# A change to a kernel

A Trainium2 kernel in Tile. Each change is traced through the code before it is run; then its result is given, and at the end why.

## The inputs

From the reference program:

~~~python
D_MODEL = 1024
BATCH = 1
SEQ = 1024
DEPTH = 2
DEC_BATCH = 8
DEC_SEQ = 8
PAST_LEN = 8192
PAGE_SIZE = 128
GLA_HEADS = 4
GLA_DK = D_MODEL // 2
GLA_DV = D_MODEL
GLA_DK_HEAD = GLA_DK // GLA_HEADS
GLA_DV_HEAD = GLA_DV // GLA_HEADS
GATE_RANK = 16
GATE_TAU = 16.0
GLA_CHUNK = 64
WINDOWS = (128, 512, 2048)
DILATIONS = (1, 4, 16)
N_GROUPS = 3
HEAD_DIM = 64
HEADS_PER_GROUP = D_MODEL // HEAD_DIM
KV_HEADS = 4
Q_PER_KV = HEADS_PER_GROUP // KV_HEADS
Q_BLOCK = 128
N_BUCKETS = 32
MAX_EXACT = 16
MAX_DISTANCE = 2048
D_FF = -(-8 * D_MODEL // (3 * 256)) * 256
EPS = 1e-6
kernel_name = 'yoco_gla_dilated_swa_decode_step'
_drawn_inputs = setup_inputs
def setup_inputs(seed: int = 0) -> dict:
    key = jax.random.key(seed)
    ks = jax.random.split(key, 20)
    n_a = DEPTH // 2
    n_b = DEPTH - n_a
    f32 = jnp.float32
    nrm = lambda k, shp, sc: jax.random.normal(k, shp, f32) * sc
    x_prompt = nrm(ks[0], (BATCH, SEQ, D_MODEL), 1.0)
    x_sample = nrm(ks[1], (DEC_BATCH, DEC_SEQ, D_MODEL), 1.0)
    state_gla = nrm(ks[2], (n_a, DEC_BATCH, GLA_HEADS, GLA_DK_HEAD, GLA_DV_HEAD), 0.5)
    cache_win1 = nrm(ks[3], (DEC_BATCH, min(WINDOWS[0], PAST_LEN), 2, KV_HEADS, HEAD_DIM), 1.0)
    cache_win2 = nrm(ks[4], (DEC_BATCH, min(WINDOWS[1], PAST_LEN), 2, KV_HEADS, HEAD_DIM), 1.0)
    cache_win3 = nrm(ks[5], (DEC_BATCH, min(WINDOWS[2], PAST_LEN), 2, KV_HEADS, HEAD_DIM), 1.0)
    norm_g = 1.0 + nrm(ks[6], (DEPTH, 4, D_MODEL), 0.02)
    w_in_a = nrm(ks[7], (n_a, D_MODEL, 2 * GLA_DK + 2 * GLA_DV + GATE_RANK), D_MODEL ** -0.5)
    w_a2 = nrm(ks[8], (n_a, GATE_RANK, GLA_DK), GATE_RANK ** -0.5)
    b_a = nrm(ks[9], (n_a, GLA_DK), 0.1)
    g_onorm = 1.0 + nrm(ks[10], (n_a, GLA_DV_HEAD), 0.02)
    w_o_a = nrm(ks[11], (n_a, GLA_DV, D_MODEL), GLA_DV ** -0.5)
    g_kv = 1.0 + nrm(ks[12], (D_MODEL,), 0.02)
    w_kv = nrm(ks[13], (D_MODEL, N_GROUPS * 2 * KV_HEADS * HEAD_DIM), D_MODEL ** -0.5)
    w_q_b = nrm(ks[14], (n_b, D_MODEL, N_GROUPS * HEADS_PER_GROUP * HEAD_DIM), D_MODEL ** -0.5)
    w_o_b = nrm(ks[15], (n_b, HEADS_PER_GROUP * HEAD_DIM, D_MODEL), (HEADS_PER_GROUP * HEAD_DIM) ** -0.5)
    rel_bias = nrm(ks[16], (N_BUCKETS, N_GROUPS * HEADS_PER_GROUP), 0.1)
    w_gate_up = nrm(ks[17], (DEPTH, D_MODEL, 2 * D_FF), D_MODEL ** -0.5)
    w_down = nrm(ks[18], (DEPTH, D_FF, D_MODEL), D_FF ** -0.5)
    return {'x_prompt': x_prompt, 'x_sample': x_sample, 'state_gla': state_gla,
            'cache_win1': cache_win1, 'cache_win2': cache_win2, 'cache_win3': cache_win3,
            'norm_g': norm_g, 'w_in_a': w_in_a, 'w_a2': w_a2, 'b_a': b_a, 'g_onorm': g_onorm,
            'w_o_a': w_o_a, 'g_kv': g_kv, 'w_kv': w_kv, 'w_q_b': w_q_b, 'w_o_b': w_o_b,
            'rel_bias': rel_bias, 'w_gate_up': w_gate_up, 'w_down': w_down}
def setup_inputs(seed=0):
    import zlib
    import numpy as np
    out = dict(_drawn_inputs(seed))
    spreads = {}
    factors = {'g_kv': 2.885}
    for name, (base, spread) in spreads.items():
        noise = np.random.default_rng([zlib.crc32(name.encode()), seed]).standard_normal(out[name].shape)
        drawn = base * np.exp(spread * noise) if base else spread * noise
        out[name] = __import__('jax').numpy.asarray(drawn.astype(out[name].dtype))
    for name, factor in factors.items():
        out[name] = (out[name] * factor).astype(out[name].dtype)
    return out
~~~

## The kernel

This version passes the check below. Parts that the changes do not touch are left out, as marked.

~~~python
from contextlib import ExitStack
import concourse.bass as bass
import concourse.tile as tile
from concourse import mybir
from concourse._compat import with_exitstack
F32 = mybir.dt.float32
F32R = mybir.dt.float32r
U8 = mybir.dt.uint8
AF = mybir.ActivationFunctionType
ALU = mybir.AluOpType
P = 128
D = 1024
KD = 8
SEQ = 1024
NB = 8
NS = 8
TOK = SEQ + NB * NS
EPS = 1e-6
CH = [(0, 384), (384, 384), (768, 320)]
TT = [[0, 128, 256], [0, 128, 256], [0, 128, 192]]
DFF = 2816
NHC = DFF // P
QSCALE = 128 ** -0.5
LEVELS = [64, 32, 16, 8, 4, 2, 1]
DIL = [1, 4, 16]
WIN = [128, 512, 2048]
NEG = -1e30
ORDER = [2, 1, 0]
LEAD = 10
EARLY = 4
MRATE = 0.65
ML = 0.65
AHEAD = 1
LATE = 1
FIRST = 5
OUTAT = 0
SUMS = 4
ORD = 1
BQ = "sync"
BO = "sync"
BT = 0
BD = 0
LASTSQ = 0
FTAG = ["aux"] * 3 + ["mm"] * 3
NEWY = 1
TICK = 4
FF = (2, 0)
SMC = 15
OSQ = (0, 0, 0)
HIF = 0
CPF = 0
GATES = 1
BANKS = dict(gq=["mm"], qk=["aux"], kpp=["nrm"], pp=["nrm", "mx"], po=["mx"], sa=["aux"], spp=["aux"], spo=["aux"], mpo=["aux"])
CLASSES = [1, 4, 8]
class Weights:
    def __init__(self, k, ahead=2):
        self.k, self.ahead = k, ahead
        self.plan, self.made, self.at = [], [], 0
    def add(self, src, shape, gain=None, cols=None):
        self.plan.append((src, shape, gain, cols))
        return len(self.plan) - 1
    def _make(self):
        k, nc = self.k, self.k.nc
        src, (a, b), gain, cols = self.plan[len(self.made)]
        n = len(self.made)
        st = k.base.tile([P, D], F32, name=f"ws{n}", tag="ws", bufs=k.nws)
        h = k.base.tile([P, D], F32R, name=f"wh{n}", tag="wh", bufs=k.nw)
        l = k.base.tile([P, D], F32R, name=f"wl{n}", tag="wl", bufs=k.nw)
        v = [t[:, :a * b].rearrange("p (a b) -> p a b", b=b) for t in (st, h, l)]
        w = b if cols is None else cols
        with k.tc.high_priority() if n > FIRST else ExitStack():
# ... lines 72 to 76 left out
            if cols is not None:
                zero = k.zeros.to_broadcast([P, a, b - w])
                nc.vector.tensor_copy(v[1][:, :, w:], zero)
                nc.vector.tensor_copy(v[2][:, :, w:], zero)
# ... lines 81 to 83 left out
            else:
                for i in range(a):
                    g = gain(i)
                    nc.scalar.activation(v[1][:, i], v[0][:, i], AF.Copy, scale=g)
                    nc.vector.scalar_tensor_tensor(
                        out=v[2][:, i], in0=v[0][:, i], scalar=g, in1=v[1][:, i].bitcast(F32),
                        op0=ALU.mult, op1=ALU.subtract)
        self.made.append((v[1], v[2]))
    def get(self, n):
        while len(self.made) <= min(n + self.ahead, len(self.plan) - 1):
            self._make()
        return self.made[n]
class Kern:
    def __init__(self, ctx, tc, ins, outs, dbg):
        self.ctx, self.tc, self.nc = ctx, tc, tc.nc
        self.i, self.o, self.dbg = ins, outs, dbg
        self.nws, self.nw = 2, 8
        self.three, self.free, self.turn = True, False, 0
        self.pace = None
        self.n = 0
    def nm(self, s):
        self.n += 1
        return f"{s}_{self.n}"
    def ps(self, tag):
        if tag == "mm" and self.three:
            self.turn = (self.turn + 1) % 3
            tag = "mx" if self.turn == 2 else "mm"
        if tag in BANKS:
            ring = BANKS[tag]
            self.turn += 1
            tag = ring[self.turn % len(ring)]
        return self.psum.tile([P, 512], F32, name=self.nm(tag), tag=tag, bufs={"mm": 2, "mx": 1, "aux": 4, "nrm": 1}[tag])
    def U(self, c, dt=F32R):
        n = CH[c][1]
        t = "U" if n == 384 else "U2"
        return self.base.tile([P, n], dt, name=self.nm("u"), tag=t, bufs=32 if n == 384 else 16)
    def Y(self, c, full=False):
        n = 384 if full else CH[c][1]
        t = "Y" if n == 384 else "Y2"
        return self.pool.tile([P, n], F32, name=self.nm("y"), tag=t, bufs=self.bufs[t])
    def T(self, dt=F32):
        return self.pool.tile([P, 384], dt, name=self.nm("t"), tag="T", bufs=self.bufs["T"])
    def H(self, dt=F32):
        return self.pool.tile([P, 384], dt, name=self.nm("h"), tag="H", bufs=self.bufs["H"])
    def small(self, w=4):
        return self.base.tile([P, 8], F32, name=self.nm("s"), tag="small", bufs=9)[:, :w]
    def mmc(self, chain, *args, **kw):
        m = self.nc.tensor.matmul(*args, **kw)
        if chain:
            self.after(m, chain[-1])
        chain.append(m.ins.name)
    def after(self, m, name):
        self.tc.add_manual_dep(
            m.ins, name, mybir.DependencyInfo(mybir.DependencyClass.NoSync, mybir.DependencyReason.DATA), reason="order")
    def mm3(self, out, w, x, start, stop):
        mm = self.nc.tensor.matmul
        m = mm(out, lhsT=w[0], rhs=x[0], start=start, stop=False)
        if self.pace and start is not None:
            self.after(m, self.pace)
        mm(out, lhsT=w[0], rhs=x[1], start=False, stop=False)
        mm(out, lhsT=w[1], rhs=x[0], start=False, stop=stop)
    def gemm(self, *args, **kw):
        for _ in self.gemm_steps(*args, **kw):
            pass
    def gemm_steps(self, ps, unit, u, c, n0, n=P, kk=None):
        nt = CH[c][1]
        w = self.W.get(unit)
        for k in range(KD):
            self.mm3(ps[:, :nt], (w[0][:, k, n0:n0 + n], w[1][:, k, n0:n0 + n]),
                     (u[k][c][0][:, :nt], u[k][c][1][:, :nt]), k == 0, k == KD - 1)
            yield
    def squares(self, sqs, src, n, k, own=None):
        nc = self.nc
        t = own or self.T()
        nc.scalar.activation(t[:, :n], src, AF.Square)
        if k % SUMS:
            nc.vector.tensor_add(sqs[-1][:, :n], sqs[-1][:, :n], t[:, :n])
        else:
            sqs.append(t)
    def rstd_col(self, acc, c, width, p):
        nc = self.nc
        accs = acc if isinstance(acc, list) else [acc]
        for x, a in enumerate(accs):
            for j, t0 in enumerate(TT[c]):
                nc.tensor.matmul(p[:, 384 + j:385 + j], lhsT=a[:, t0:t0 + P], rhs=self.ones,
                                 start=x == 0 and j == 0, stop=x == len(accs) - 1 and j == 2)
        ms, r = self.small(3), self.small(3)
        nc.vector.tensor_scalar(ms, p[:, 384:387], 1.0 / width, EPS, ALU.mult, ALU.add)
        nc.gpsimd.tensor_tensor(out=r, in0=ms, in1=self.mhalf[:, :3], op=ALU.pow)
        return r
    def rstd(self, acc, c, width):
        p = self.ps("nrm")
        r = self.rstd_col(acc, c, width, p)
        for j, t0 in enumerate(TT[c]):
            self.nc.tensor.transpose(p[:, t0:t0 + P], r[:, j:j + 1].to_broadcast([P, P]), self.ident)
        return p
    def split_u(self, src, c):
        nc, n = self.nc, CH[c][1]
        h, l = self.U(c), self.U(c)
        nc.scalar.activation(h, src[:, :n], AF.Copy)
        nc.vector.tensor_sub(l, src[:, :n], h.bitcast(F32))
        return h, l
    def prenorm(self, u, hs, acc, c, g, rb=None):
        nc, n = self.nc, CH[c][1]
        rb = rb or self.rstd(acc, c, D)
        for k in range(KD):
            t = self.T()
            if g is None:
                nc.vector.tensor_mul(t[:, :n], hs[k][:, :n], rb[:, :n])
            else:
                nc.vector.scalar_tensor_tensor(
                    out=t[:, :n], in0=hs[k][:, :n], scalar=self.gain(g, k), in1=rb[:, :n],
                    op0=ALU.mult, op1=ALU.mult)
            u[k][c] = self.split_u(t, c)
    def gain(self, row, k):
        return self.gains[:, row * KD + k:row * KD + k + 1]
    def residual(self, c, own=False):
        hs = []
        for k in range(KD):
            t = self.H()[:, :CH[c][1]] if own else self.U(c, F32)
            self.nc.sync.dma_start(out=t, in_=self.hT[c][k])
            hs.append(t)
        return hs
    def postnorm(self, ys, acc, c, g, hs, keep):
        nc, n = self.nc, CH[c][1]
        rb = self.rstd(acc, c, D)
        sq = []
        for k in range(KD):
            x = y = ys[k][:, :n]
            if not keep and c < 2 and NEWY:
                ys[k] = self.Y(c)
                y = ys[k][:, :n]
            nc.vector.scalar_tensor_tensor(out=y, in0=x, scalar=self.gain(g, k), in1=rb[:, :n], op0=ALU.mult, op1=ALU.mult)
            add = nc.vector if k in (1, 3, 5, 7) else nc.gpsimd
            add.tensor_add(y, y, hs[k])
            self.squares(sq, y, n, k)
            if keep:
                nc.sync.dma_start(out=self.hT[c][k], in_=y)
        return sq
    def setup(self):
        nc, tc, ctx = self.nc, self.tc, self.ctx
        self.base = ctx.enter_context(tc.tile_pool(name="base", bufs=1))
        self.psum = ctx.enter_context(tc.tile_pool(name="psum", bufs=1, space=bass.MemoryType.PSUM))
        b = self.base
        self.ident = b.tile([P, P], F32, name="ident")
        nc.sync.dma_start(out=self.ident, in_=self.i["c_ident"])
        self.mask8 = b.tile([P, NB], F32, name="mask8")
        self.ones = b.tile([P, 1], F32, name="ones")
        nc.vector.memset(self.ones, 1.0)
        self.mhalf = b.tile([P, 4], F32, name="mhalf")
        nc.vector.memset(self.mhalf, -0.5)
        self.zeros = b.tile([P, 1, 1], F32, name="zeros")
        nc.vector.memset(self.zeros, 0.0)
        self.hT = [[tc.dram_tile([P, n], F32, name=f"hT{c}_{k}") for k in range(KD)] for c, (_, n) in enumerate(CH)]
        self.oT = [[tc.dram_tile([P, n], F32, name=f"oT{c}_{k}") for k in range(KD)] for c, (_, n) in enumerate(CH)]
        self.bT = [[tc.dram_tile([P, n], F32, name=f"bT{h}_{c}") for c, (_, n) in enumerate(CH)] for h in range(4)]
        self.bs = []
        self.rT = [[tc.dram_tile([P, n], F32, name=f"rT{c}_{k}") for k in range(KD)] for c, (_, n) in enumerate(CH)]
        dt = tc.dram_tile
        self.hr = [[dt([P, D], F32, name=f"hr{c}_{j}") for j in range(3)] for c in range(3)]
        self.kvs = [dt([SEQ, 512], F32, name=f"kvs{g}") for g in range(3)]
        self.kvn = [dt([NB * NS, 512], F32, name=f"kvn{g}") for g in range(3)]
        self.ext = [dt([16, 384], F32, name=f"ext{g}") for g in range(6)]
        self.og = [[dt([2, P, SEQ], F32, name=f"og{g}_{c}") for c in range(4)] for g in range(3)]
        self.sts = [[dt([SEQ, 8], F32, name=f"sts{g}_{c}") for c in range(4)] for g in range(3)]
        self.qs = [[dt([4, 64, 64], F32, name=f"qs{g}_{c}") for c in range(4)] for g in range(3)]
        self.os = [dt([P, NB * P], F32, name=f"os{g}") for g in range(3)]
        self.sml = b.tile([P, 3, 2, NB], F32, name="sml")
        self.gains = b.tile([P, 78], F32, name="gains")
        self.W = Weights(self)
        self.shifts = self.cache_shifts()
        W, i = self.W, self.i
        def col(src, n0, n=P):
            return W.add(src[:, n0:n0 + n].rearrange("(k p) n -> p k n", p=P), (KD, P), cols=None if n == P else n)
        def col4(src, k0, n0, gain=None):
            return W.add(src[k0 * P:(k0 + 4) * P, n0:n0 + 256].rearrange("(k p) n -> p k n", p=P), (4, 256), gain)
        def col2(src, k0, n0, gain=None):
            return W.add(src[k0 * P:(k0 + 2) * P, n0:n0 + 512].rearrange("(k p) n -> p k n", p=P), (2, 512), gain)
        def row(src, k):
            return W.add(src[k * P:(k + 1) * P, :].rearrange("p (a n) -> p a n", a=1), (1, D))
        w_in = i["w_in_a"][0]
        self.u_a = col(w_in, 3072, 16)
        self.u_q, self.u_k, self.u_v = [0] * 4, [0] * 4, [0] * 4
        for h in range(4):
            self.u_q[h] = col(w_in, h * P)
            self.u_k[h] = col(w_in, 512 + h * P)
            self.u_v[h] = [col4(w_in, k0, 1024 + h * 256) for k0 in (0, 4)]
        self.u_r = [col(w_in, 2048 + m * P) for m in range(8)]
        self.u_g, self.u_u, self.u_d = [0, 0], [0, 0], [0, 0]
        self.ffn_units(0, col, row)
        gkv = lambda k0: (lambda j: self.gain(8, k0 + j))
        gq = lambda k0: (lambda j: self.gain(4, k0 + j))
        self.u_kv = [[col2(i["w_kv"], k0, g * 512, gkv(k0)) for k0 in (0, 2, 4, 6)] for g in range(3)]
        self.u_cq = {}
        for g in ORDER:
# ... lines 279 to 282 left out
    def ffn_units(self, l, col, row):
        i = self.i
        if l == 0:
            self.u_o = [col(i["w_o_a"][0], m * P) for m in range(8)]
        gu, dn = i["w_gate_up"][l], i["w_down"][l]
        self.u_g[l], self.u_u[l], self.u_d[l] = [0] * NHC, [0] * NHC, [0] * NHC
        for m in range(NHC // 2):
            for c in (2 * m, 2 * m + 1):
                self.u_g[l][c] = col(gu, c * P)
                self.u_u[l][c] = col(gu, DFF + c * P)
            for c in (2 * m, 2 * m + 1):
                self.u_d[l][c] = row(dn, c)
    def params(self):
        nc = self.nc
        st = self.H()
        nc.scalar.dma_start(out=st[0:64, :P], in_=self.i["norm_g"].rearrange("l f (k p) -> (l f k) p", p=P))
        nc.scalar.dma_start(out=st[64:72, :P], in_=self.i["g_kv"].rearrange("(k p) -> k p", p=P))
        nc.scalar.dma_start(out=st[72:76, :P], in_=self.i["b_a"].rearrange("o (k p) -> (o k) p", p=P))
        nc.scalar.dma_start(out=st[76:78, :P], in_=self.i["g_onorm"].rearrange("o (k p) -> (o k) p", p=P))
        pt = self.ps("aux")
        nc.tensor.transpose(pt[:, :78], st[0:78, :P], self.ident[0:78, 0:78])
        nc.scalar.activation(self.gains, pt[:, :78], AF.Copy)
    def params2(self):
        nc = self.nc
        self.lmask = self.pool.tile([P, 6, P], U8, name="lmask")
        for x in range(2):
            lm = self.H()
            nc.scalar.dma_start(out=lm, in_=self.i["c_lmask"][:, x * 384:(x + 1) * 384])
            nc.vector.tensor_copy(self.lmask[:, 3 * x:3 * x + 3].rearrange("p l i -> p (l i)"), lm)
        self.wa2 = [self.H(), self.H()]
        for c in range(3):
            for e in range(2):
                nc.scalar.dma_start(out=self.wa2[e][32 * c:32 * c + 16, :256], in_=self.i["w_a2"][0][:, e * 256:(e + 1) * 256])
        nc.sync.dma_start(out=self.mask8, in_=self.i["c_mask8"])
    def bias_rows(self):
        nc = self.nc
        rb = self.H()
        nc.scalar.dma_start(out=rb[0:32, :48], in_=self.i["rel_bias"])
        nc.vector.memset(rb[32:33, :48], NEG)
        ohs = []
        for x in range(6):
            ohs.append(self.H())
            getattr(nc, BQ).dma_start(out=ohs[x][0:33], in_=self.i["c_onehot"][x])
        for x in range(6):
            g, oh = x % 3, ohs[x]
            pb = self.ps("aux")
            nc.tensor.matmul(pb[0:16, :384], lhsT=rb[0:33, g * 16:(g + 1) * 16], rhs=oh[0:33], start=True, stop=True)
            t = self.T() if BT else self.H()
            if BD:
# ... lines 332 to 335 left out
    def cache_shifts(self):
        res = []
        for g, parts in ((2, 8), (1, 2), (0, 1)):
            n = (WIN[g] - NS) // parts
            for b in range(NB):
                to = self.o[7 + g][b].rearrange("w k c d -> w (k c d)")
                src = self.i[f"cache_win{g + 1}"][b].rearrange("w k c d -> w (k c d)")
                res += [(to[x * n:(x + 1) * n], src[NS + x * n:NS + (x + 1) * n]) for x in range(parts)]
        return res
    def load_x(self, c):
        nc, t0 = self.nc, CH[c][0]
        xs, parts = [], []
        for j in range(3):
            if c == 2 and j == 2:
                src, r = self.i["x_sample"].rearrange("b s d -> (b s) d"), 64
            else:
                src, r = self.i["x_prompt"][0, t0 + j * P:t0 + (j + 1) * P], P
            views = []
            if c == 0:
                row = self.wslot("wl" if (j + c) % 2 else "wh")
                nc.sync.dma_start(out=row, in_=src)
            for x, n0 in enumerate(range(0, D, 384)):
                w = min(384, D - n0)
                if c == 0:
# ... lines 360 to 367 left out
    def x_norm(self, c, parts):
        nc = self.nc
        sums = self.base.tile([P, 9], F32, name=self.nm("xq"))
        for r, w, v, x in parts:
            nc.scalar.activation(self.T()[0:r, :w], v, AF.Square, accum_out=sums[0:r, x:x + 1])
        ms, r = self.small(3), self.small(3)
        if c == 2:
            nc.vector.memset(sums[64:128, 6:9], 1.0)
        nc.vector.tensor_reduce(out=ms, in_=sums.rearrange("p (j x) -> p j x", x=3), op=ALU.add, axis=mybir.AxisListType.X)
        nc.vector.tensor_scalar(ms, ms, 1.0 / D, EPS, ALU.mult, ALU.add)
        nc.gpsimd.tensor_tensor(out=r, in0=ms, in1=self.mhalf[:, :3], op=ALU.pow)
        return r
    def turn_x(self, c, xs):
# ... lines 381 to 384 left out
        for k in range(KD):
            pt = self.ps("aux")
            for j in range(3):
                m = 64 if (c == 2 and j == 2) else P
                nc.tensor.transpose(pt[:, j * P:j * P + m], xs[j][k], self.ident[0:m, 0:m])
            h = self.Y(c)
            nc.vector.tensor_copy(h[:, :n], pt[:, :n])
            nc.sync.dma_start(out=self.hT[c][k], in_=h[:, :n])
            hs.append(h)
        p = self.ps("nrm")
        for j in range(3):
            m = 64 if (c == 2 and j == 2) else P
            nc.tensor.transpose(p[:, j * P:j * P + m], r[0:m, j:j + 1].to_broadcast([m, P]), self.ident[0:m, 0:m])
        return hs, p
    def evac(self, ps, c, scale=None):
        nc, n = self.nc, CH[c][1]
        t = self.Y(c)
        with self.tc.high_priority():
            nc.scalar.activation(t[:, :n], ps[:, :n], AF.Copy, scale=1.0 if scale is None else scale)
        return t
    def proj_v(self, u, h, c, vs):
        nc, n = self.nc, CH[c][1]
        vs += [self.Y(c, full=True) for _ in range(2)]
        wv = [self.W.get(x) for x in self.u_v[h]]
        for j, t0 in enumerate(TT[c]):
            ps = self.ps("mm")
            for k in range(KD):
                w = wv[k // 4]
                self.mm3(ps[:, :256], (u[k][c][0][:, t0:t0 + P], u[k][c][1][:, t0:t0 + P]),
                         (w[0][:, k % 4], w[1][:, k % 4]), k == 0, k == KD - 1)
                yield
# ... lines 416 to 418 left out
    def gates(self, h, cs):
        nc = self.nc
        tm = []
        for c in cs:
            n = CH[c][1]
            pz = self.ps("aux")
            nc.tensor.matmul(pz[:, :n], lhsT=self.wa2[h // 2][32 * c:32 * c + 16, h % 2 * P:(h % 2 + 1) * P],
                             rhs=self.aT[32 * c:32 * c + 16, :n], start=True, stop=True)
            t, m = self.T(), self.T()
            ba = self.gains[:, 72 + h:73 + h]
            nc.scalar.activation(t[:, :n], pz[:, :n], AF.Abs, bias=ba)
            nc.vector.tensor_scalar(m[:, :n], pz[:, :n], ba, 0.0, ALU.add, ALU.min)
            x = nc.scalar.activation(t[:, :n], t[:, :n], AF.Exp, scale=-1.0)
            tm.append((t, m))
        last = x.ins.name
        for c, (t, m) in zip(cs, tm):
# ... lines 435 to 440 left out
            for s0, w in segs:
                nc.vector.tensor_tensor_scan(out=b[:, s0:s0 + w], data0=m[:, s0:s0 + w], data1=t[:, s0:s0 + w],
                                             initial=0.0, op0=ALU.add, op1=ALU.subtract)
            if h:
                nc.sync.dma_start(out=self.bT[h][c], in_=b[:, :n])
            else:
                self.bs.append(b)
    def gate(self, h, c):
        if h == 0:
            return self.bs[c]
        b = self.Y(c)
        self.nc.sync.dma_start(out=b[:, :CH[c][1]], in_=self.bT[h][c])
        return b
    def gla(self, h, c, q, k, b, vs, S, more, side, rate):
# ... lines 455 to 457 left out
        nt = npr // P
        mm = nc.tensor.matmul
        att = self.H()
        av = att[:, :npr].rearrange("p (j i) -> p j i", i=P)
        s0, s1 = 256, 320
        def prods(a, bq, small):
            pl = self.ps("aux")
            for j in range(nt):
                mm(pl[:, j * P:(j + 1) * P], lhsT=a[:, j * P:(j + 1) * P], rhs=bq[:, j * P:(j + 1) * P], start=True, stop=True)
            if sample and small:
                mm(pl[:, s0:s1], lhsT=a[:, 192:320], rhs=bq[:, s0:s1], start=True, stop=True)
            return pl
        pl = prods(k, q, True)
        nc.vector.tensor_mul(av, pl[:, :npr].rearrange("p (j i) -> p j i", i=P),
                             self.ident.unsqueeze(1).to_broadcast([P, nt, P]))
        if sample:
            nc.vector.tensor_mul(att[64:128, s0:s1], pl[64:128, s0:s1], self.ident[64:128, 64:128])
        for li, s in enumerate(LEVELS):
            if li == OUTAT:
                self.gla_out()
            w = n if (sample and s <= 4) else npr
            f = self.T()
            def vw(t):
                return t[:, :w].rearrange("p (g e s) -> p g e s", e=2, s=s)
            fv, bv, qv, kv = vw(f), vw(b), vw(q), vw(k)
            ng = w // (2 * s)
            ref = bv[:, :, 0, s - 1:s].to_broadcast([P, ng, s])
            nc.vector.tensor_sub(fv[:, :, 0, :], ref, bv[:, :, 0, :])
            nc.vector.tensor_sub(fv[:, :, 1, :], bv[:, :, 1, :], ref)
            nc.scalar.activation(f[:, :w], f[:, :w], AF.Exp, scale=1.0 / 16)
            nc.vector.tensor_mul(fv[:, :, 0, :], fv[:, :, 0, :], kv[:, :, 0, :])
            nc.vector.tensor_mul(fv[:, :, 1, :], fv[:, :, 1, :], qv[:, :, 1, :])
# ... lines 490 to 495 left out
            else:
                pl = prods(f, f, s <= 4)
                msk = self.lmask[:, li - 1]
                nc.vector.copy_predicated(av, msk.unsqueeze(1).to_broadcast([P, nt, P]),
                                          pl[:, :npr].rearrange("p (j i) -> p j i", i=P))
                if sample and s <= 4:
                    nc.vector.copy_predicated(att[64:128, s0:s1], msk[64:128, 64:128], pl[64:128, s0:s1])
        qt, kt = self.H(), self.H()
        nc.scalar.activation(qt[:, :n], b[:, :n], AF.Exp, scale=1.0 / 16)
        eb = self.small(8)
        nc.vector.tensor_copy(eb[:, :nt], qt[:, :npr].rearrange("p (j i) -> p j i", i=P)[:, :, P - 1])
        last = b[:, :npr].rearrange("p (j i) -> p j i", i=P)[:, :, P - 1:P]
        nc.vector.tensor_sub(kt[:, :npr].rearrange("p (j i) -> p j i", i=P), last.to_broadcast([P, nt, P]),
                             b[:, :npr].rearrange("p (j i) -> p j i", i=P))
        if sample:
            ebs = self.small(8)
            nc.vector.tensor_copy(ebs, qt[:, s0:s1].rearrange("p (j i) -> p j i", i=NS)[:, :, NS - 1])
            lasts = b[:, s0:s1].rearrange("p (j i) -> p j i", i=NS)[:, :, NS - 1:NS]
            nc.vector.tensor_sub(kt[:, s0:s1].rearrange("p (j i) -> p j i", i=NS), lasts.to_broadcast([P, NB, NS]),
                                 b[:, s0:s1].rearrange("p (j i) -> p j i", i=NS))
        nc.scalar.activation(kt[:, :n], kt[:, :n], AF.Exp, scale=1.0 / 16)
        nc.vector.tensor_mul(qt[:, :n], qt[:, :n], q[:, :n])
        nc.vector.tensor_mul(kt[:, :n], kt[:, :n], k[:, :n])
        pk = self.ps("aux")
        for j, t0 in enumerate(TT[c]):
            nc.tensor.transpose(pk[:, j * P:(j + 1) * P], kt[:, t0:t0 + P], self.ident)
        ktT = self.H()
        nc.scalar.activation(ktT[:, :384], pk[:, :384], AF.Copy)
        for x in more:
            self.gates(*x)
        po = [self.ps("aux") for _ in range(2)]
        ch = [[], []]
        for j in range(nt):
            sl = slice(j * P, (j + 1) * P)
            for f in range(2):
                fs = slice(f * P, (f + 1) * P)
                self.mmc(ch[f], po[f][:, sl], lhsT=vs[f][:, sl], rhs=att[:, sl], start=True, stop=S is None)
                if S is not None:
                    self.mmc(ch[f], po[f][:, sl], lhsT=S[:, fs], rhs=qt[:, sl], start=False, stop=True)
            pS = self.ps("aux")
            for f in range(2):
                mm(pS[:, f * P:(f + 1) * P], lhsT=ktT[:, sl], rhs=vs[f][:, sl], start=True, stop=True)
            Sn = self.H()[:, :256]
            if S is None:
                nc.vector.tensor_copy(Sn, pS[:, :256])
            else:
                nc.vector.scalar_tensor_tensor(out=Sn, in0=S, scalar=eb[:, j:j + 1], in1=pS[:, :256],
                                               op0=ALU.mult, op1=ALU.add)
            S = Sn
        if sample:
            nc.sync.dma_start(out=self.o[2][0, 0, h], in_=S)
            for bb in range(NB):
                Sb = self.H()
                nc.scalar.dma_start(out=Sb[:, :256], in_=self.i["state_gla"][0, bb, h])
                for f in range(2):
                    self.mmc(ch[f], po[f][:, s0 + bb * NS:s0 + (bb + 1) * NS], lhsT=Sb[:, f * P:(f + 1) * P],
                       rhs=qt[:, s0 + bb * NS:s0 + (bb + 1) * NS], start=bb == 0, stop=False)
                km = self.T()
                nc.vector.tensor_scalar(km[64:128, :P], ktT[64:128, 256:384], self.mask8[64:128, bb:bb + 1], None, ALU.mult)
                pS = self.ps("aux")
                for f in range(2):
                    mm(pS[:, f * P:(f + 1) * P], lhsT=km[64:128, :P], rhs=vs[f][64:128, 256:384], start=True, stop=True)
                nc.vector.scalar_tensor_tensor(out=Sb[:, :256], in0=Sb[:, :256], scalar=ebs[:, bb:bb + 1], in1=pS[:, :256],
                                               op0=ALU.mult, op1=ALU.add)
                nc.scalar.dma_start(out=self.o[6][0, bb, h], in_=Sb[:, :256])
                for _ in range(rate):
                    next(side, None)
            for f in range(2):
                self.mmc(ch[f], po[f][:, s0:s1], lhsT=vs[f][64:128, 256:384], rhs=att[64:128, s0:s1], start=False, stop=True)
        og, sq = [], []
        for f in range(2):
            o = self.OT()
            nc.scalar.activation(o[:, :n], po[f][:, :n], AF.Copy)
            sq.append(self.T())
            nc.scalar.activation(sq[f][:, :n], o[:, :n], AF.Square)
            og.append(o)
        nc.vector.tensor_add(sq[0][:, :n], sq[0][:, :n], sq[1][:, :n])
        p = self.ps("nrm")
        self.normed = (h, c, og, p, self.rstd_col(sq[0], c, 256, p))
        return S
    def OT(self):
        return self.H()
    def gla_out(self):
        if self.normed is None:
            return
        nc = self.nc
        (h, c, og, p, r), self.normed = self.normed, None
        n = CH[c][1]
        for j, t0 in enumerate(TT[c]):
            nc.tensor.transpose(p[:, t0:t0 + P], r[:, j:j + 1].to_broadcast([P, P]), self.ident)
        for f in range(2):
            o = og[f]
            nc.vector.scalar_tensor_tensor(out=o[:, :n], in0=o[:, :n], scalar=self.gains[:, 76 + f:77 + f],
                                           in1=p[:, :n], op0=ALU.mult, op1=ALU.mult)
            nc.sync.dma_start(out=self.oT[c][2 * h + f], in_=o[:, :n])
    def proj_a(self, u, c):
        n = CH[c][1]
        ps = self.ps("mm")
        self.gemm(ps, self.u_a, u, c, 0)
        self.nc.scalar.activation(self.aT[32 * c:32 * c + 16, :n], ps[0:16, :n], AF.Copy)
    def proj_qkv(self, u, h, c, made):
        ps, vs = self.ps("mm"), []
        yield from self.gemm_steps(ps, self.u_q[h], u, c, 0)
        q = self.evac(ps, c, QSCALE)
        ps = self.ps("mm")
        yield from self.gemm_steps(ps, self.u_k[h], u, c, 0)
        k = self.evac(ps, c)
        yield from self.proj_v(u, h, c, vs)
        made.append((q, k, vs))
    def proj_r(self, u, c):
        for m in range(8):
            ps = self.ps("mm")
            yield from self.gemm_steps(ps, self.u_r[m], u, c, 0)
            t = self.evac(ps, c)
            self.nc.sync.dma_start(out=self.rT[c][m], in_=t[:, :CH[c][1]])
    def layer0(self):
        u = [[None] * 3 for _ in range(KD)]
        xs = [self.load_x(0)]
        self.params()
        self.W.get(self.u_a)
        self.aT, self.normed = self.H(), None
        steps = [(h, c) for h in range(4) for c in range(3)]
        made = []
        for c in range(4):
            if c < 3:
                hs, acc = self.turn_x(c, xs[c])
                if c == 0:
                    self.params2()
                if c < 2:
                    xs.append(self.load_x(c + 1))
                self.prenorm(u, hs, None, c, 0, acc)
            if c:
                self.proj_a(u, c - 1)
                for _ in self.proj_qkv(u, 0, c - 1, made):
                    pass
        S = None
        for s, (h, c) in enumerate(steps):
# ... lines 633 to 642 left out
            if c == GATES and h < 3:
                more.append((h + 1, range(3)))
            if s + 3 < len(steps):
                side = self.proj_qkv(u, *steps[s + 3], made)
            else:
                side = self.proj_r(u, c)
            S = self.gla(h, c, q, k, b, vs, S if c else None, more, side, 5 if s < 11 else 8)
# ... lines 650 to 652 left out
    def out_prep(self, *args, **kw):
        u = [[None] * 3 for _ in range(KD)]
        for _ in self.prep_steps(u, *args, **kw):
            pass
        return u
    def prep_steps(self, u, l, c, k0=0, so=None):
        nc, n = self.nc, CH[c][1]
        for k in range(k0, KD):
            if l == 0 or so:
                t = self.T()
            else:
# ... lines 664 to 666 left out
            if so:
                nc.sync.dma_start(out=t[:, :256], in_=self.oT[c][k][:, :256])
                nc.gpsimd.tensor_copy(t[:, 256:320], so[k // 4][:, k % 4 * 64:(k % 4 + 1) * 64])
            else:
                nc.sync.dma_start(out=t[:, :n], in_=self.oT[c][k])
# ... lines 672 to 701 left out
    def op_part(self, ps, u, c, x, m, xu=None):
        n = CH[c][1]
        w = self.W.get(self.u_op[x][m // 2])
        ms = slice(m % 2 * P, (m % 2 + 1) * P)
        for k in range(EARLY):
            x0, x1 = u[k][c]
            self.mm3(ps[:, :n], (w[0][:, k, ms], w[1][:, k, ms]), (x0[:, :n], x1[:, :n]),
                     k == 0 and xu != 1, k == EARLY - 1 and xu != 0)
            yield
    def out_late(self):
        self.W.ahead = LATE
        for c in range(2):
            while self.merged < 3 * (c + 1):
                yield
            if len(self.us) == c:
                self.us.append(self.out_prep(1, c, EARLY))
                yield
            if c == 0:
                for m in range(8):
                    yield from self.op_late(0, m)
    def op_late(self, c, m):
        ps = self.ps("gq")
        yield from self.op_part(ps, self.us[c][EARLY:], c, 1, m)
        y = self.part[c][m]
        with self.tc.high_priority():
            self.nc.vector.tensor_add(y, y, ps[:, :CH[c][1]])
    def out_square(self, ys, acc, c, m):
        nc, n = self.nc, CH[c][1]
        if OSQ[c] and len(acc) < 2:
            acc.append(self.H())
            t = acc[-1]
# ... lines 733 to 735 left out
        else:
            t = self.T()
        nc.scalar.activation(t[:, :n], ys[m][:, :n], AF.Square)
        a = acc[m % len(acc)]
        if t is not a:
            eng = nc.gpsimd if m % 2 and len(acc) > 1 and OSQ[c] == 2 else nc.vector
            eng.tensor_add(a[:, :n], a[:, :n], t[:, :n])
    def out_gemm(self, l, u, c, side=iter(())):
        ys, acc = [], []
# ... lines 745 to 758 left out
    def out_norm(self, ys, acc, u2, c, g_post, g_pre, rows):
        nc = self.nc
        hs = self.residual(c, not rows and c < 2)
        acc = self.postnorm(ys, acc, c, g_post, hs, not rows)
        self.prenorm(u2, ys, acc, c, g_pre)
        if rows:
            self.side.append(self.out_rows(ys, c))
    def out_rows(self, ys, c):
        nc = self.nc
        for j, t0 in enumerate(TT[c]):
            for k0 in range(0, KD, 3):
                w = min(3, KD - k0) * P
                pt = self.ps("nrm")
                for k in range(k0, k0 + w // P):
                    nc.tensor.transpose(pt[:, (k - k0) * P:(k - k0 + 1) * P], ys[k][:, t0:t0 + P], self.ident)
                t = self.T()
                if k0 == 3:
# ... lines 776 to 780 left out
    def tick(self, n):
        while n and self.side:
            n -= 1
            self.ticked += 1
            next(self.side[0])
            if self.ticked % 9 == 0:
                self.side.pop(0)
# ... lines 788 to 814 left out
    def gate_up(self, l, u, m, c):
# ... lines 816 to 820 left out
        t = self.pool.tile([P, 384], F32, name=self.nm("g"), tag="G", bufs=1)
# ... lines 822 to 842 left out
    def ffn(self, l, u, late, finish):
# ... lines 844 to 847 left out
        def flush(keep):
            while len(todo) > keep:
                p, c = todo.pop(0)
                if p == 0 and self.side:
                    self.tick(9 * (c + 1) - self.ticked)
                self.down(l, hid, p, c, ys)
        def gu(p, c):
            for m in (2 * p, 2 * p + 1):
                hid[m][c] = self.gate_up(l, u, m, c)
                self.tick(TICK)
# ... lines 858 to 882 left out
    def finish_norm(self, c, ys, g_post, u2, g_pre):
        nc, n = self.nc, CH[c][1]
        acc = []
        for k in range(KD):
            self.squares(acc, ys[k][:, :n], n, k)
        hs = self.residual(c)
        acc = self.postnorm(ys, acc, c, g_post, hs, True)
        self.prenorm(u2, ys, acc, c, g_pre)
    def kv_group(self, u, g, cs):
        nc = self.nc
        for c in cs:
            for j, t0 in enumerate(TT[c]):
                smp = c == 2 and j == 2
                ps = self.ps("mm")
                for k in range(KD):
                    w = self.W.get(self.u_kv[g][k // 2])
                    self.mm3(ps, (u[k][c][0][:, t0:t0 + P], u[k][c][1][:, t0:t0 + P]),
                             (w[0][:, k % 2], w[1][:, k % 2]), k == 0, k == KD - 1)
                tok = CH[c][0] + t0
                r = slice(64, 128) if smp else slice(0, P)
                for e in range(2):
# ... lines 904 to 918 left out
        if 2 in cs:
            nc.gpsimd.dma_start(out=self.o[7 + g][:, WIN[g] - NS:].rearrange("b i k c d -> b i (k c d)"),
                                in_=self.kvn[g].rearrange("(b i) n -> b i n", i=NS))
    def tl(self, tag, shape, dt=F32):
        return self.pool.tile(shape, dt, name=self.nm(tag), tag=tag, bufs=self.bufs[tag])
    def proj_cq(self, u, c, g, q):
        nc = self.nc
        wq = [self.W.get(x) for x in self.u_cq[c, g]]
        def tile(i):
            while len(q) <= i:
                q.append(self.tl("Q", [P, SEQ]) if g == 2 else self.tl("Q", [P, 2, 512], F32R))
            return q[i]
        for ch, (t0, n) in enumerate(CH):
            n1 = min(n, SEQ - t0)
            for j in range(2):
                ps = self.ps("gq")
# ... lines 935 to 940 left out
                with self.tc.high_priority():
                    if g == 2:
                        nc.scalar.activation(tile(j).rearrange("p (r m) -> p r m", r=8)[:, :, t0 // 8:(t0 + n1) // 8],
                                             ps[:, :n1].rearrange("p (m r) -> p r m", r=8), AF.Copy, scale=0.125)
                    else:
                        for h in range(2):
                            a, b = max(t0, h * 512), min(t0 + n1, h * 512 + 512)
                            if a >= b:
                                continue
                            r = 4 if g else 1
                            t = tile(2 * h + j).rearrange("p e (r m) -> p e r m", r=r)
                            pv = ps[:, a - t0:b - t0].rearrange("p (m r) -> p r m", r=r)
                            o = slice((a - h * 512) // r, (b - h * 512) // r)
                            for e in range(2):
                                hi, lo = slice(e * 64, e * 64 + 64), slice(64 - e * 64, 128 - e * 64)
                                nc.scalar.activation(t[hi, e, :, o], pv[hi], AF.Copy, scale=0.125)
                                nc.vector.scalar_tensor_tensor(
                                    out=t[lo, e, :, o], in0=pv[hi], scalar=0.125, in1=t[hi, e, :, o].bitcast(F32),
                                    op0=ALU.mult, op1=ALU.subtract)
                    if n1 < n:
                        qn = self.tl("qn", [P, NB * NS])
                        nc.scalar.activation(qn, ps[:, n1:n], AF.Copy, scale=0.125)
                if n1 < n:
                    nc.sync.dma_start(out=self.qs[g][c][2 * j:2 * j + 2].rearrange("e d t -> (e d) t"), in_=qn)
    def attend_load(self, c, g):
# ... lines 966 to 969 left out
        for hq in range(4):
            t = self.tl("bias", [P, 256])
            nc.sync.dma_start(out=t[:, :w], in_=bass.AP(tensor=ext.tensor, offset=ext.offset + (4 * c + hq) * 384,
                                                        ap=[[1, P], [1, w]]))
            bias.append(t)
        yield bias
        for hf in range(2):
            raw = self.tl("K", [P, 4, 3, 64])
            for x, off in enumerate((0, 0, 256)):
                t = raw[:, :, x]
                src = self.kvs[g][:, off + c * 64:off + (c + 1) * 64]
# ... lines 981 to 993 left out
            for t in range(4):
                nc.tensor.transpose(pt[:, t * P:(t + 1) * P], raw[:, t, 0:2].rearrange("p e d -> p (e d)"), self.ident)
            if g == 2:
                kT = self.tl("KT", [P, 512])
# ... lines 998 to 1003 left out
    def attend(self, c, g, q, load):
        nc = self.nc
        mm = nc.tensor.matmul
        bias = next(load)
        kv = [next(load)]
        late = None
        order = (0, 2, 4, 6, 1, 3, 5, 7) if g == 1 else range(8)
        rs = self.tl("rs", [P, 8, 8]) if g else None
        for i, t in enumerate(order):
            if i == 1:
                kv.append(next(load))
# ... lines 1015 to 1051 left out
            for hq in range(4):
                pv = ps[hq % 2][:, (hq // 2) * 256:(hq // 2) * 256 + w]
                s = self.tl("S", [P, 256])
                nc.vector.tensor_tensor_reduce(s[:, :w], pv, bias[hq][:, :w][:, ::-1], -1.0, 1e38,
                                               ALU.add, ALU.min, row[:, hq:hq + 1])
                nc.scalar.activation(s[:, :w], s[:, :w], AF.Exp, bias=row[:, hq:hq + 1], scale=-1.0,
                                     accum_out=row[:, 4 + hq:5 + hq])
                pr.append(s)
# ... lines 1060 to 1069 left out
    def attend_out(self, c, g, nk, pr, v, out, dst):
        nc = self.nc
        mm = nc.tensor.matmul
        pT = []
        for kt in range(nk):
            pp = self.ps("pp")
            for x, hq in enumerate((0, 2, 1, 3)):
                m = nc.tensor.transpose(pp[:, x * P:(x + 1) * P], pr[hq][:, kt * P:(kt + 1) * P], self.ident)
            h, l = self.tl("PT", [P, 512], F32R), self.tl("PT", [P, 512], F32R)
            nc.scalar.activation(h, pp, AF.Copy)
# ... lines 1080 to 1096 left out
        if g:
            nc.sync.dma_start(out=self.og[g][c].rearrange("e p (t n) -> p e t n", t=8)[:, :, dst], in_=out)
        yield m.ins.name
        if g == 0:
            self.ready[c] += 1
    def merge(self, c):
        nc = self.nc
        for h in range(2):
# ... lines 1105 to 1107 left out
            for e in range(2):
                a = self.wslot("wh")
                o1, o2 = a[:, :512], a[:, 512:]
                nc.sync.dma_start(out=o1, in_=self.og[1][c][e, :, h * 512:(h + 1) * 512])
                nc.sync.dma_start(out=o2.rearrange("p (t m) -> p t m", t=8),
                                  in_=self.og[2][c][e].rearrange("p (t m) -> p t m", t=8)[:, :, h * 64:(h + 1) * 64])
                ov.append((o1, o2))
            while self.ready[c] < 4 * h + 4:
# ... lines 1116 to 1134 left out
            for x in range(2):
                nc.vector.tensor_copy(rows[x], self.zeros.to_broadcast([P, 2, 72]))
                for g in range(3):
                    hi, lo = [rows[x][:, :, 32 * g + y:32 * g + y + 4] for y in (0, 4)]
# ... lines 1139 to 1142 left out
            for i in range(4):
                nc.tensor.transpose(pt[0:72, i * P:(i + 1) * P], rows[i // 2][:, i % 2], self.ident)
            th = [self.tl("row", [P, 256], F32R) for _ in range(2)]
            for x in range(2):
                nc.scalar.activation(th[x][0:72], pt[0:72, x * 256:x * 256 + 256], AF.Copy)
            yield
            for e in range(2):
                oe, (o1, o2) = o[:, e], ov[e]
                for g, t, r in ((1, o1, 4), (2, o2, 8), (0, oe, 1)):
                    pb = self.ps("mpo")
                    rows8 = slice(32 * g, 32 * g + 8)
                    for x in range(2):
                        nc.tensor.matmul(pb[:, x * 256:x * 256 + 256], lhsT=sel[rows8, e * P:e * P + P], rhs=th[x][rows8],
                                         start=True, stop=True)
                    if g:
# ... lines 1158 to 1160 left out
                    yield
                add = nc.vector if c == 3 and h else nc.gpsimd
                for t, r in ((o1, 4), (o2, 8)):
                    ev = oe.rearrange("p (m r) -> p m r", r=r)
                    add.tensor_add(ev, ev, t.rearrange("p (r m) -> p m r", r=r))
                for ch, x0, x1 in (((0, 0, 384), (1, 384, 512)) if h == 0 else ((1, 0, 256), (2, 256, 512))):
                    y0 = 512 * h + x0 - CH[ch][0]
# ... lines 1168 to 1171 left out
    def spread_setup(self):
        nc = self.nc
        sel = self.tl("sel", [P, 256], F32R)
        i = self.ident[0:72]
        s = self.tl("S", [P, 256])
        for g in range(3):
# ... lines 1178 to 1188 left out
    def wslot(self, tag, dt=F32):
        return self.base.tile([P, D], dt, name=self.nm("x"), tag=tag, bufs=self.nw)
# ... lines 1191 to 1229 left out
        def fetch(kv):
            cw = self.i[f"cache_win{g + 1}"][b, :, kv].rearrange("(m r) c d -> m r (c d)", r=step)
            res = []
            for x in range(0, n, 4):
                w = min(4, n - x)
                t = self.wslot(tags[x // 4])
                nc.sync.dma_start(out=t[:, :w * 256].rearrange("m (r n) -> m r n", r=w), in_=cw[:, x:x + w])
                res.append(t)
            return res
        def cls(ts, r, p):
            return ts[r // 4][:, (r % 4) * 256 + p * P:(r % 4) * 256 + (p + 1) * P]
        def cols(t, r):
            if g == 0:
                return t
            if g == 2:
                return t[:, r * 8:(r + 1) * 8]
            return t.rearrange("k (e r x) -> k r e x", e=2, r=4)[:, r]
        def half(t, p):
            return t[:, p * 64:(p + 1) * 64]
# ... lines 1249 to 1286 left out
        ps = self.ps("sa")
# ... lines 1288 to 1364 left out
        acc = []
# ... lines 1366 to 1368 left out
        r = self.rstd_col(acc, c, D, self.ps("nrm"))
        for j, t0 in enumerate(TT[c]):
# ... lines 1371 to 1385 left out
        def samples(smp, g, bs, tags=("wh", "wl")):
            gens = [self.sample(g, b, *smp, tags) for b in bs]
            next(gens[0])
            for x, e in enumerate(gens):
                for y, _ in enumerate(e):
                    if y == 3 and x + 1 < len(gens):
                        next(gens[x + 1])
                    yield
            self.sampling -= 1
            if not self.sampling:
                self.W.ahead = AHEAD
        def advance(last=False):
            for e in list(side):
                e[2] += e[1]
                while e[2] >= 1 or last:
                    e[2] -= 1
                    if next(e[0], self) is self:
                        side.remove(e)
                        break
        def early():
            while merged[0] < EARLY // 2:
                yield
            yield from self.out_early()
            yield from self.out_late()
        def merging(c):
            while merged[0] < c:
                yield
            yield from self.merge(c)
            merged[0] += 1
# ... lines 1415 to 1460 left out
    def run(self):
# ... lines 1462 to 1464 left out
        with tc.tile_pool(name="p1", bufs=1) as self.pool:
# ... lines 1466 to 1480 left out
        with tc.tile_pool(name="p3", bufs=1) as self.pool:
# ... lines 1482 to 1485 left out
        with tc.tile_pool(name="p4", bufs=1) as self.pool:
# ... lines 1487 to 1491 left out
NAMES = ["x_prompt", "x_sample", "state_gla", "cache_win1", "cache_win2", "cache_win3", "norm_g", "w_in_a", "w_a2",
# ... lines 1493 to 1516 left out
def yoco_step_kernel(ctx, tc, ins, outs, dbg=None):
    k = Kern(ctx, tc, ins, outs, dbg)
    k.run()
    return k
_OUTS = [((1, 1024, 1024), "float32"), ((8, 8, 1024), "float32"), ((1, 1, 4, 128, 256), "float32"),
# ... lines 1522 to 1524 left out
def kernel(**inputs):
# ... lines 1526 to 1534 left out
    for name, a in host.items():
        arrays[f"in_{name}_dram"] = a
        ins[name] = nc.dram_tensor(f"in_{name}_dram", a.shape, _mybir.dt.from_np(a.dtype), kind="ExternalInput").ap()
    for i, (shape, dtype) in enumerate(_OUTS):
        dt = _mybir.dt.from_np(_np.dtype(dtype))
        outs.append(nc.dram_tensor(f"out_{i}_dram", shape, dt, kind="ExternalOutput").ap())
# ... lines 1541 to 1545 left out
~~~

## The check

Each version is built for the chip and then run in the instruction-level simulator with its race detector on. The run must end, and the outputs must be finite and agree with the reference within bounds. A version can fail by a data race, a semaphore race, a deadlock, NaN or inf, wrong values, a read of memory that it has not written, or a refusal by the build. The simulator fills memory that was never written with NaN and refuses most reads of bytes that still belong to an earlier tile. Tile gives a tile its slot at its first write; tiles of one tag take their slots in the order in which the code first writes them, while other ready work may be reordered; a deadlock over slots is found when the kernel is built.

## Change 1, to the kernel above

~~~diff
--- before.py
+++ after.py
@@ -171,12 +171,16 @@
         nc.vector.tensor_scalar(ms, p[:, 384:387], 1.0 / width, EPS, ALU.mult, ALU.add)
         nc.gpsimd.tensor_tensor(out=r, in0=ms, in1=self.mhalf[:, :3], op=ALU.pow)
         return r
-    def rstd(self, acc, c, width):
+    def rstd(self, acc, c):
+        nc, n = self.nc, CH[c][1]
         p = self.ps("nrm")
-        r = self.rstd_col(acc, c, width, p)
-        for j, t0 in enumerate(TT[c]):
-            self.nc.tensor.transpose(p[:, t0:t0 + P], r[:, j:j + 1].to_broadcast([P, P]), self.ident)
-        return p
+        accs = acc if isinstance(acc, list) else [acc]
+        for x, a in enumerate(accs):
+            nc.tensor.matmul(p[:, :n], lhsT=self.mean.to_broadcast([P, P]), rhs=a[:, :n], start=x == 0, stop=x == len(accs) - 1)
+        r = self.T()
+        nc.vector.tensor_scalar(r[:, :n], p[:, :n], EPS, None, ALU.add)
+        nc.gpsimd.tensor_tensor(out=r[:, :n], in0=r[:, :n], in1=self.mhalf[:, 0:1].to_broadcast([P, n]), op=ALU.pow)
+        return r
     def split_u(self, src, c):
         nc, n = self.nc, CH[c][1]
         h, l = self.U(c), self.U(c)
@@ -185,7 +189,7 @@
         return h, l
     def prenorm(self, u, hs, acc, c, g, rb=None):
         nc, n = self.nc, CH[c][1]
-        rb = rb or self.rstd(acc, c, D)
+        rb = rb or self.rstd(acc, c)
         for k in range(KD):
             t = self.T()
             if g is None:
@@ -206,7 +210,7 @@
         return hs
     def postnorm(self, ys, acc, c, g, hs, keep):
         nc, n = self.nc, CH[c][1]
-        rb = self.rstd(acc, c, D)
+        rb = self.rstd(acc, c)
         sq = []
         for k in range(KD):
             x = y = ys[k][:, :n]
@@ -228,8 +232,10 @@
         self.ident = b.tile([P, P], F32, name="ident")
         nc.sync.dma_start(out=self.ident, in_=self.i["c_ident"])
         self.mask8 = b.tile([P, NB], F32, name="mask8")
-        self.ones = b.tile([P, 1], F32, name="ones")
+        ones = b.tile([P, 2], F32, name="ones")
+        self.ones, self.mean = ones[:, 0:1], ones[:, 1:2]
         nc.vector.memset(self.ones, 1.0)
+        nc.vector.memset(self.mean, 1.0 / D)
         self.mhalf = b.tile([P, 4], F32, name="mhalf")
         nc.vector.memset(self.mhalf, -0.5)
         self.zeros = b.tile([P, 1, 1], F32, name="zeros")
@@ -567,11 +573,10 @@
             o = self.OT()
             nc.scalar.activation(o[:, :n], po[f][:, :n], AF.Copy)
             sq.append(self.T())
-            nc.scalar.activation(sq[f][:, :n], o[:, :n], AF.Square)
+            nc.scalar.activation(sq[f][:, :n], o[:, :n], AF.Square, scale=(D / 256) ** 0.5)
             og.append(o)
         nc.vector.tensor_add(sq[0][:, :n], sq[0][:, :n], sq[1][:, :n])
-        p = self.ps("nrm")
-        self.normed = (h, c, og, p, self.rstd_col(sq[0], c, 256, p))
+        self.normed = (h, c, og, self.rstd(sq[0], c))
         return S
     def OT(self):
         return self.H()
@@ -579,10 +584,8 @@
         if self.normed is None:
             return
         nc = self.nc
-        (h, c, og, p, r), self.normed = self.normed, None
+        (h, c, og, p), self.normed = self.normed, None
         n = CH[c][1]
-        for j, t0 in enumerate(TT[c]):
-            nc.tensor.transpose(p[:, t0:t0 + P], r[:, j:j + 1].to_broadcast([P, P]), self.ident)
         for f in range(2):
             o = og[f]
             nc.vector.scalar_tensor_tensor(out=o[:, :n], in0=o[:, :n], scalar=self.gains[:, 76 + f:77 + f],
~~~

### Trace

**1. The diff, hunk by hunk.**
- `rstd`: loses `width` and the calls to `rstd_col` and the three transposes. It gains a broadcast matmul into `p[:, :n]` (tag `nrm`), a tile of tag `T`, a VectorE add of EPS and a GpSimd `pow`. It returns SBUF instead of PSUM.
- `prenorm` and `postnorm`: the call drops `D`.
- `setup`: `ones` becomes [P,2], with `self.ones` and `self.mean` as columns, and one more memset.
- `gla`: Square gains scale `(D / 256) ** 0.5`. `normed` has four entries, and its last is the `T` tile from `rstd`.
- `gla_out`: unpacks four entries and does no transposes.

**2. Does the matmul compute the same mean in the same layout?** Out = lhsT.T @ rhs. With `lhsT=self.mean.to_broadcast([P, P])`, lhsT[p,m] = 1/1024 for all p and m, so out[m,t] = sum over p of a[p,t]/1024, the same on every output partition m. The old form put r[t] in column t on every partition through the transposes. The layout agrees. For a D-wide norm, `squares` with SUMS = 4 builds two accumulators, k 0..3 and 4..7. x = 0 has start True and stop False; x = 1 has start False and stop True. Their sum covers 8*128 = 1024 rows. 1/1024 is exact in fp32. With one accumulator, start and stop are both True.

**3. Is the 256-wide norm scaled right?** The scale is (1024/256)**0.5 = 2.0, and ACTIVATE computes func(scale * in), so each square is multiplied by 4. 4/1024 = 1/256. EPS is added after the mean, as before. `o` itself is not scaled, since the Square writes `sq[f]`. The values agree.

**4. Ranges and PSUM.** Chunks 0 and 1 have n = 384, which is 1536 bytes in a 2 KiB bank. Chunk 2 has n = 320. The old TT[2] = [0,128,192] covered 0..320 with an overlap; now one write covers 0..320. The accumulators are written on `[:, :n]` in `squares`, `out_square` and `gla`, so `rhs=a[:, :n]` reads written bytes. Column 384 onward is no longer touched in this function. The first matmul has start=True and its accumulation group is alone in its bank, so the following start=False adds onto set bits over the same columns. No other start intervenes in this tile.

**5. Operand legality.** The matmul has fp32 on both sides and SBUF inputs. A step of 0 in the free dimension of the stationary operand already occurs where `r[...].to_broadcast` is the data of a transpose; the partition dimension still steps one row. The VectorE add reads PSUM and writes fp32 SBUF, and its `EPS, None, ALU.add` form has a counterpart in the `km` line. The GpSimd `pow` reads `r` and `mhalf`, both SBUF, so the ban on GpSimd in PSUM is kept. `mhalf[:, 0:1].to_broadcast([P, n])` is written by `memset(self.mhalf, -0.5)`. In-place in0 and out have the same pattern, and each Q7 core works on its own partitions.

**6. The readers of rb.** `scalar_tensor_tensor` and `tensor_mul` in `prenorm`, `postnorm` and `gla_out` now take two SBUF inputs. Both start at partition 0, so no pair starts in different quadrants and no hang condition forms. `turn_x` still supplies a PSUM `p` as `rb`, and `rb or` takes it without calling `rstd`. The GpSimd write of r followed by VectorE reads is a cross-engine dependency on a pool tile, which Tile orders.

**7. New names.** `self.ones` is column 0 and is still [P,1] for `rhs=self.ones` in `rstd_col`, whose remaining visible caller, perhaps the sample code, passes `D`. `self.mean` is column 1, with its own memset in `setup`, before any norm. The extra column grows the base pool by at most a padding unit.

**8. Removed ordering.** In `gla`, the old `nrm` slot (one buffer) stayed held from `rstd_col` to the transposes in the next `gla`. Now its last reader is the EPS add, so the bank frees earlier. Tags `small` and `nrm` lose holders, which cannot create a slot cycle.

**9. Does the new T tile make a slot cycle in gla?** At the end of `gla` sq[0] and sq[1] are live, 2 slots, and both have had their last read before r's first write. The next `gla` uses `H` and PSUM in `prods`, and at li == OUTAT == 0 runs `self.gla_out()` before `f = self.T()`. So r's last reader precedes the next visible T request. Side steps (`proj_qkv`, `proj_r`) put their results in `Y`. `gates` over range(3) holds three (t, m) pairs before its second loop in written order, so likely six T slots exist in that pool. It runs after `gla_out` when called from `more`. Lines 633 to 642 are left out and may request T.

**10. And in postnorm?** On entry two accumulators may be live; the matmuls release them before r's first write. k = 0: rb and sq0. k = 1: rb, sq0 and a temporary, 3. k = 4: rb, sq0, sq4. k = 5: rb, sq0, sq4 and a temporary, 4. k = 6: the same 4. The old peak was 3. Slots come from a free pool, so a long-lived rb occupies one slot and does not block a rotation; sq0 already outlived six other T tiles. In `prenorm` after it: the two accumulators, then r and temporaries.

In written order the peak is therefore four T buffers wherever `postnorm` runs. The first pool likely has at least six by step 9. `self.bufs["T"]` for the later pools stands in left-out lines of `run`. With 3 there, k = 5 would wait on slots whose readers come later. No printed line shows 3.

**11. Other callers.** Any left-out call of `rstd` with three arguments would raise at build. The printed ones are all changed; `finish_norm` and `out_norm` go through `postnorm` and `prenorm`. `normed` is set to None in `layer0`, and its only visible unpacker matches the new tuple. If T belongs to a pool that closes, `og` in H belongs to the same one, so the existing flush covers both.

**12. Weighing.** Arithmetic, layout, coverage, operands and initialisation close. The riskiest new access is the long-lived `T` tile in `postnorm`, raising the live count from 3 to 4. For the first pool the six tiles of `gates` likely close it; for the later pools the number is unseen. The forecast is a pass, with a slot deadlock as the main remaining danger.

Verdict before the run: it passes the check (chance of passing: 77 in 100).

### Result

The version passed the check. It also gave the right result on a Trainium2 chip.

## Why change 1 passed

A near version produced NaN or inf:

~~~text
NonfiniteError: dt.float32@y_1225_7293_set:[[384, 128], [1, 384]]_acted has 46834 nonfinite elements, 95.28401692708334%
~~~

From that version to this one:

~~~diff
--- before.py
+++ after.py
@@ -178,6 +178,8 @@
         for x, a in enumerate(accs):
             nc.tensor.matmul(p[:, :n], lhsT=self.mean.to_broadcast([P, P]), rhs=a[:, :n], start=x == 0, stop=x == len(accs) - 1)
-        nc.vector.tensor_scalar(p[:, :n], p[:, :n], EPS, None, ALU.add)
-        return p
+        r = self.T()
+        nc.vector.tensor_scalar(r[:, :n], p[:, :n], EPS, None, ALU.add)
+        nc.gpsimd.tensor_tensor(out=r[:, :n], in0=r[:, :n], in1=self.mhalf[:, 0:1].to_broadcast([P, n]), op=ALU.pow)
+        return r
     def split_u(self, src, c):
         nc, n = self.nc, CH[c][1]
~~~

Most fragile is what the norm's consumers multiply by. The new matmul gives the mean square on every partition: 1/1024 from `self.mean`, and for the 256-wide norm squares scaled by 4, so 4/1024 = 1/256. `prenorm`, `postnorm` and `gla_out` multiply by `rstd`'s return value as is, so it must be (mean + EPS)^-0.5. The `pow` line with `self.mhalf`, set to -0.5, makes it so. It must run on an SBUF copy, since the Trainium skill says GpSimd cannot access PSUM; hence `r = self.T()`.

The near version added EPS in `p` and returned `p`, with no `pow`. Each such norm then multiplied by the mean square, so a vector of magnitude a came out near a³ instead of near 1. Through successive norms that growth likely passed the fp32 range. The message fits: it names a [128, 384] tile `y_...`, hence of the `Y` tag, and counts 46834 of 49152 elements nonfinite, 95.28%. It does not name the first operation to overflow. The deciding rule, the meaning of the returned factor, comes from the code.

The trace in hindsight. The forecast was right. Steps 2, 3 and 5 decide it, though step 5 checks the `pow` only for legality and for who writes `mhalf`, never stating that consumers need the inverse root. Step 8 is false: the old slot was held "to the transposes in the next `gla`"; its last reader was `in1=p[:, :n]` in `gla_out`. Step 7's "sample code" is a guess, the enclosing function being left out. Step 10's recount holds: peak four live `T` tiles against three before. The pass settles its doubt about later pools, as step 11's about unseen three-argument calls and step 9's about left-out `layer0` lines.

To carry over. When a norm's helper is rewritten, check that what it returns is still the factor its callers multiply by, inverse root included, and that a GpSimd `pow` works on an SBUF copy whose longer life fits the tag's slots.
